# A change to a kernel

A Trainium2 kernel in Tile. Each change is traced through the code before it is run; then its result is given, and at the end why.

## The inputs

From the reference program:

~~~python
D_MODEL = 1024
BATCH = 1
SEQ = 1024
DEPTH = 1
N_META = 16
GRID_W = 64
EPS = 1e-6
MLA_HEADS = 8
MLA_NOPE = 128
MLA_ROPE = 64
MLA_V = 128
MLA_Q_RANK = 256
MLA_KV_RANK = 256
MLA_WIDTH = MLA_HEADS * MLA_V
ROPE_BASE = 10000.0
Q_BLOCK = 128
NA_HEADS = 16
NA_HEAD_DIM = 64
NA_WIDTH = NA_HEADS * NA_HEAD_DIM
NA_WIN_R = 8
NA_WIN_C = 16
D_INNER = MLA_WIDTH + NA_WIDTH
IN_SIZES = (MLA_Q_RANK, MLA_KV_RANK, MLA_ROPE, MLA_WIDTH, NA_WIDTH, NA_WIDTH, NA_WIDTH, NA_WIDTH)
D_IN_PROJ = sum(IN_SIZES)
kernel_name = "hybrid_mla_neighbourhood_attention_encoder_layer"
_drawn_inputs = setup_inputs
def setup_inputs(seed: int = 0) -> dict:
    key = jax.random.key(seed)
    ks = jax.random.split(key, 20)
    f32 = jnp.float32
    def nrm(k, shape, scale):
        return jax.random.normal(k, shape, f32) * scale
    def gain(k, shape):
        return 1.0 + 0.05 * jax.random.normal(k, shape, f32)
    return {
        "x": jax.random.normal(ks[0], (BATCH, SEQ, D_MODEL), f32),
        "meta_tokens": nrm(ks[1], (N_META, D_MODEL), 1.0),
        "norm_w": gain(ks[2], (DEPTH, D_MODEL)),
        "w_in": nrm(ks[3], (DEPTH, D_MODEL, D_IN_PROJ), D_MODEL ** -0.5),
        "q_lat_norm_w": gain(ks[4], (DEPTH, MLA_Q_RANK)),
        "kv_lat_norm_w": gain(ks[5], (DEPTH, MLA_KV_RANK)),
        "w_uq": nrm(ks[6], (DEPTH, MLA_Q_RANK, MLA_HEADS * (MLA_NOPE + MLA_ROPE)), MLA_Q_RANK ** -0.5),
        "w_ukv": nrm(ks[7], (DEPTH, MLA_KV_RANK, MLA_HEADS * (MLA_NOPE + MLA_V)), MLA_KV_RANK ** -0.5),
        "mla_qn_w": gain(ks[8], (DEPTH, MLA_NOPE)),
        "mla_qpe_w": gain(ks[9], (DEPTH, MLA_ROPE)),
        "mla_kn_w": gain(ks[10], (DEPTH, MLA_NOPE)),
        "mla_kpe_w": gain(ks[11], (DEPTH, MLA_ROPE)),
        "na_q_norm_w": gain(ks[12], (DEPTH, NA_HEAD_DIM)),
        "na_k_norm_w": gain(ks[13], (DEPTH, NA_HEAD_DIM)),
        "na_rel_bias": nrm(ks[14], (DEPTH, NA_HEADS, 2 * NA_WIN_R - 1, 2 * NA_WIN_C - 1), 0.5),
        "na_meta_bias": nrm(ks[15], (DEPTH, NA_HEADS, N_META), 0.5),
        "w_out": nrm(ks[16], (DEPTH, D_INNER, D_MODEL), D_INNER ** -0.5),
    }
def setup_inputs(seed=0):
    import zlib
    import numpy as np
    out = dict(_drawn_inputs(seed))
    spreads = {}
    factors = {'norm_w': 7.907,
     'q_lat_norm_w': 8.0,
     'kv_lat_norm_w': 8.0,
     'mla_qn_w': 8.0,
     'mla_qpe_w': 8.0,
     'mla_kn_w': 8.0,
     'mla_kpe_w': 8.0,
     'na_q_norm_w': 8.0,
     'na_k_norm_w': 8.0,
     'na_meta_bias': 5.907}
    for name, (base, spread) in spreads.items():
        noise = np.random.default_rng([zlib.crc32(name.encode()), seed]).standard_normal(out[name].shape)
        drawn = base * np.exp(spread * noise) if base else spread * noise
        out[name] = jnp.asarray(drawn.astype(out[name].dtype))
    for name, factor in factors.items():
        out[name] = (out[name] * factor).astype(out[name].dtype)
    return out
~~~

## The kernel

This version passes the check below. Parts that the changes do not touch are left out, as marked.

~~~python
from contextlib import ExitStack
import numpy as np
import concourse.bass as bass
import concourse.tile as tile
from concourse import mybir
from concourse._compat import with_exitstack
from concourse.masks import make_identity
F32 = mybir.dt.float32
F32R = mybir.dt.float32r
AF = mybir.ActivationFunctionType
ALU = mybir.AluOpType
AX = mybir.AxisListType
PSUM = bass.MemoryType.PSUM
DRAM = bass.MemoryType.DRAM
P = 128
D = 1024
NC = D // P
NT = 8
NM = 16
H = 8
NPAIR = 8
ROWS, COLS = 16, 64
# ... lines 23 to 28 left out
WI = 400
WE = 272
KS = 144
L = 1040
# ... lines 33 to 38 left out
def hybrid_layer(ctx, tc, x, meta, norm_w, w_na, w_g, w_lat, lat_w, w_uq, w_ukv, vec128, qpe_w, kpe_w,
                 na_w, rel_bias, meta_bias, w_out, c_rope, c_ropem, c_sel, c_rowmask, c_imask, out):
    nc = tc.nc
    ctx.enter_context(tc.manual_schedule(engines={mybir.EngineType.PE}))
    V, S, G, T = nc.vector, nc.scalar, nc.gpsimd, nc.tensor
    const = ctx.enter_context(tc.tile_pool(name="const", bufs=1))
    dram = ctx.enter_context(tc.tile_pool(name="dram", bufs=1, space=DRAM))
# ... lines 46 to 53 left out
    def load_bc(ap, n, name, pool=const):
        t = pool.tile([P, n], F32, name=name)
        nc.sync.dma_start(t, bass.AP(tensor=ap.tensor, offset=ap.offset, ap=[[0, P], [1, n]]))
        return t
    base_d = dram.tile([16, P, NB * ROWS], F32, name="base_d")
    g_d = dram.tile([16, P, D], F32, name="g_d")
    y_d = dram.tile([16, P, D], F32, name="y_d")
    small = ctx.enter_context(tc.tile_pool(name="small", bufs=6))
    def rstd(ss, n, cnt, np_=P):
        v = small.tile([P, n], F32, name="rs_v", tag=f"rs_v{n}")[:np_]
        y = small.tile([P, n], F32, name="rs_y", tag=f"rs_y{n}")[:np_]
        t = small.tile([P, n], F32, name="rs_t", tag=f"rs_t{n}")[:np_]
        if isinstance(cnt, float):
            G.tensor_scalar(v, ss, cnt, EPS, op0=ALU.mult, op1=ALU.add)
        else:
            G.tensor_tensor(v, ss, cnt[:np_], op=ALU.mult)
            G.tensor_scalar(v, v, EPS, None, op0=ALU.add)
        G.tensor_tensor(y, v, mhalf[:np_, :n], op=ALU.pow)
        G.tensor_tensor(t, y, y, op=ALU.mult)
        G.tensor_tensor(t, t, v, op=ALU.mult)
        G.tensor_scalar(t, t, -0.5, 1.5, op0=ALU.mult, op1=ALU.add)
        G.tensor_tensor(y, y, t, op=ALU.mult)
        return y
    def lo_of(dst, src, hi, eng=V):
        eng.tensor_tensor(dst, src, f(hi), op=ALU.subtract)
    def mm(o, l, r, start, stop):
# ... lines 80 to 88 stand in the diff
    hTl = hp.tile([P, NC, D], F32R, name="hTl")
    hM = hp.tile([P, NC, NM], F32R, name="hM")
    hMl = hp.tile([P, NC, NM], F32R, name="hMl")
    def bank(tag):
        return psA.tile([P, 512], F32, name=f"ps_{tag}", tag=tag)
    def h_of(t, lo):
# ... lines 95 to 110 stand in the diff
    def proj(acc, t, w, s0, s1, c0=0, c1=NC):
        for c in range(c0, c1):
            for a, b in ((0, 0), (0, 1), (1, 0)):
                mm(acc, h_of(t, a)[:, c, :], w[b](c)[:, s0:s1],
                   c == 0 and a == 0 and b == 0, c == NC - 1 and a == 1)
    gctx = ExitStack()
    gp = gctx.enter_context(tc.tile_pool(name="gp", bufs=2))
# ... lines 118 to 129 stand in the diff
        r = rstd(ss, 1, 1.0 / D, n)
        h = sp.tile([P, D], F32, name="h", bufs=3)[:n]
        V.scalar_tensor_tensor(h, xt, r[:, 0:1], nwb[:n], op0=ALU.mult, op1=ALU.mult)
        hn[t] = h
    def h_tr(t):
        n = P if t < NT else NM
        h = hn.pop(t)
        for hf in range(2):
            ps = bank("tr" if hf else "o").rearrange("p (c q) -> p c q", c=4)[:, :, :n]
            for c in range(4):
                tr(ps[:, c, :], h[:, (hf * 4 + c) * P:(hf * 4 + c + 1) * P])
            cs = slice(hf * 4, hf * 4 + 4)
            dh = hT[:, cs, t * P:(t + 1) * P] if t < NT else hM[:, cs, :]
            dl = hTl[:, cs, t * P:(t + 1) * P] if t < NT else hMl[:, cs, :]
            S.copy(dh, ps)
            lo_of(dl, ps, dh)
    def gate(blk, w, s0, hf):
        acc = bank("acc" if hf else "s")
        ts_ = slice(hf * 512, hf * 512 + 512)
        for c in range(NC):
            mm(acc, w[0](c)[:, s0:s0 + P], hT[:, c, ts_], c == 0, False)
            mm(acc, w[0](c)[:, s0:s0 + P], hTl[:, c, ts_], False, False)
            mm(acc, w[1](c)[:, s0:s0 + P], hT[:, c, ts_], False, c == NC - 1)
        th = gp.tile([P, 512], F32, name="th")
        S.activation(th, acc, AF.Tanh, scale=0.5)
# ... lines 155 to 170 stand in the diff
    gate(1, gw, P, 0)
    h_tr(6)
    h_tr(7)
    gate(2, gw, 2 * P, 0)
    h_tr(NT)
    for b in range(3):
        gate(b, gw, b * P, 1)
    sel = load(c_sel, [120, ROWS, P], "sel", sp1)
    selr = sp1.tile([120, ROWS, P], F32R, name="selr")
    S.copy(selr, sel)
    rmask = load(c_rowmask, [P, ROWS], "rmask", sp1)
    rb = sp1.tile([120, 16, NB], F32, name="rb")
# ... lines 183 to 185 left out
    rbh = sp1.tile([120, 16, NB], F32R, name="rbh")
    rbl = sp1.tile([120, 16, NB], F32R, name="rbl")
    S.copy(rbh, rb)
    lo_of(rbl, rb, rbh)
    base = sp1.tile([P, 16, NB, ROWS], F32, name="base")
    def bias_rows(rk):
        ps = bank("tr" if rk % 2 else "o")[:, :384].rearrange("p (h b) -> p h b", h=16)
# ... lines 193 to 195 left out
    for gr in range(1, 6):
        gw = g_load(gr)
# ... lines 198 to 210 left out
    np1 = nx.enter_context(tc.tile_pool(name="na1", bufs=1, reuse_waits="tile"))
    np2 = nx.enter_context(tc.tile_pool(name="na2", bufs=2, reuse_waits="tile"))
# ... lines 213 to 217 left out
    PT = {}
    for j in range(2):
        for k in ("hi", "lo"):
            PT[j, k] = np1.tile([P, 4 * 384], F32R, name=f"PT{j}{k}")
    st = {}
    def na_load(p):
        d = st[p] = {}
        d["w"] = w_load(lambda k: w_na[p, :, 2 * k:2 * k + 2, :], 384)
    def na_bias(p):
# ... lines 227 to 231 left out
        b7 = np2.tile([P, 2, WE], F32, name="b7", bufs=1)
        mb = metab[:, 2 * p:2 * p + 2, :]
        im = imask[:, None, :].to_broadcast([P, 2, WI])
        G.tensor_copy(b0[:, :, 0:128], bs[:, :, 128:256])
        G.tensor_copy(b0[:, :, 128:144], mb)
        G.tensor_copy(b0[:, :, 144:272], bs[:, :, 256:384])
        for o, bb, w in ((0, 0, 128), (144, 8, 128), (288, 16, 112)):
            G.tensor_tensor(bi[:, :, o:o + w], bs[:, :, bb * 16:bb * 16 + w], im[:, :, o:o + w], op=ALU.add)
        G.memset(bi[:, :, 128:144], NEG)
        G.tensor_copy(bi[:, :, 272:288], mb)
        G.tensor_copy(b7[:, :, 0:128], bs[:, :, 0:128])
        G.tensor_copy(b7[:, :, 128:144], mb)
        G.tensor_copy(b7[:, :, 144:272], bs[:, :, 128:256])
        d["bi"], d["b0"], d["b7"] = bi, b0, b7
    def v_split(dst, src, n):
        s2 = src.rearrange("p (j d) -> p j d", j=2)
        S.copy(dst[:n, 0:4:3, :], s2)
        lo_of(dst[:n, 1:3, :], s2, dst[:n, 0:4:3, :])
    def na_nat(src, n, width):
# ... lines 251 to 257 stand in the diff
        r = rstd(ss, g, 1.0 / 64, n)
        r3 = raw.rearrange("p (g d) -> p g d", g=g)
        V.tensor_tensor(r3, r3, r[:, :, None].to_broadcast([n, g, 64]), op=ALU.mult)
        return raw
    def kslot(d, k, t0, t1, meta_):
        a = d[k].rearrange("p (t k) -> p t k", k=KS)[:, t0:t1]
        return a[:, :, :NM] if meta_ else a[:, :, NM:]
    def na_meta(p):
        d = st[p]
        d["kT"] = np2.tile([P, NT * KS], F32R, name="kT")
        d["kTl"] = np2.tile([P, NT * KS], F32R, name="kTl")
        d["V"], d["q"], d["ql"], d["nat"] = {}, {}, {}, {}
        acc = bank("acc")
        proj(acc[:NM, :256], NT, d["w"], 128, 384)
        Vm = np2.tile([NM, 4, 64], F32R, name="Vm")
        v_split(Vm, acc[:NM, 128:256], NM)
        d["Vm"] = Vm
        d["natm"] = na_nat(acc[:NM, :128], NM, 128)
    def na_meta_tr(p):
        d = st[p]
        ps = bank("tr")
        tr(ps[:, :NM], d["natm"])
        pb = ps[:, None, :NM].to_broadcast([P, NT, NM])
        S.copy(kslot(d, "kT", 0, NT, True), pb)
        lo_of(kslot(d, "kTl", 0, NT, True), pb, kslot(d, "kT", 0, NT, True))
# ... lines 283 to 289 stand in the diff
        d = st[p]
        nat = d["nat"].pop(t)
        ps = bank("tr")
        tr(ps[:, :P], nat[:, :P])
        tr(ps[:, P:2 * P], nat[:, P:])
        qh = np2.tile([P, P], F32R, name="qh", bufs=4)
        ql = np2.tile([P, P], F32R, name="ql", bufs=4)
        kh, kl = kslot(d, "kT", t, t + 1, False)[:, 0], kslot(d, "kTl", t, t + 1, False)[:, 0]
        S.copy(kh, ps[:, P:2 * P])
        lo_of(kl, ps[:, P:2 * P], kh)
        S.activation(qh, ps[:, :P], AF.Copy, scale=qkwn)
        V.scalar_tensor_tensor(ql, ps[:, :P], qkwn, f(qh), op0=ALU.mult, op1=ALU.subtract)
        d["q"][t], d["ql"][t] = qh, ql
    def na_vp(p, t):
        d = st[p]
        vp = np2.tile([P, 4, 64], F32R, name="Vp", bufs=3)
        nc.sync.dma_start(f(vp[:NM]), f(d["Vm"]))
        nc.sync.dma_start(f(vp[NM:]), f(d["V"][t + 1][:112]))
# ... lines 308 to 310 left out
    def na_qk(p, t):
# ... lines 312 to 317 left out
        for j in range(2):
# ... lines 319 to 323 left out
            sb = np2.tile([P, WI], F32, name="s_sb", bufs=3)[:, :w]
# ... lines 325 to 331 left out
    def na_ptr(p, t, j):
        d = st[p]
        base_c = (t % 4) * 384
        sb = d["p", j]
        ps = bank("tr")
# ... lines 337 to 351 left out
    def na_pv(p, t):
# ... lines 353 to 378 left out
        if i == 3:
            y = np2.tile([P, 512], F32, name="y_na")
            for j in range(2):
                a, b = slice(64 * j, 64 * j + 64), slice(64 - 64 * j, 128 - 64 * j)
                S.copy(y[a], d["o"][j][b])
                V.tensor_tensor(y[a], y[a], d["o"][j][a], op=ALU.add)
            d["y"] = y
            gt = np2.tile([P, 512], F32, name="gt")
            nc.sync.dma_start(gt, g_d[8 + p, :, hf * 512:hf * 512 + 512])
            d["gt"] = gt
            r = small.tile([P, 4, 2], F32, name="nr", bufs=2)
            V.reciprocal(r, d["sum", hf])
            rw = np2.tile([P, 4, 2, 64], F32, name="nrw", bufs=1)
            V.tensor_copy(rw, r[:, :, :, None].to_broadcast([P, 4, 2, 64]))
            d["rw"] = rw
    def na_fin(p, hf):
        d = st[p]
        rp = bank("tr")
        for n in range(4):
            tr(rp[:, n * P:(n + 1) * P], d["rw"][:, n].rearrange("p a b -> p (a b)"))
        gt, y = d["gt"], d["y"]
# ... lines 400 to 418 stand in the diff
        if on(pr):
            proj(acc[:, :384], t, st[p]["w"], 0, 384, 0, 4)
        if on(b):
            na_pv(*divmod(b, NT))
        if on(a):
            na_ptr(*divmod(a, NT), 0)
        if on(pr):
            proj(acc[:, :384], t, st[p]["w"], 0, 384, 4, 6)
        if on(a):
# ... lines 428 to 443 stand in the diff
    lctx = ctx.enter_context(ExitStack())
    latp = lctx.enter_context(tc.tile_pool(name="latp", bufs=1, side="right", reuse_waits="tile"))
    mk = lctx.enter_context(tc.tile_pool(name="mk", bufs=2, side="right", reuse_waits="tile"))
    qlT = [latp.tile([P, 2, D], F32R, name=f"qlT{i}") for i in range(2)]
    klT = [latp.tile([P, 2, L], F32R, name=f"klT{i}") for i in range(2)]
    KH = latp.tile([P, L], F32R, name="KH")
    KL = latp.tile([P, L], F32R, name="KL")
    v128 = load(vec128, [P, 2], "v128", latp)
    qkw = latp.tile([P, 1], F32, name="qkw")
    V.tensor_tensor(qkw, v128[:, 0:1], v128[:, 1:2], op=ALU.mult)
    def rope_tab(dst, wb, cs, n, nt):
        for k in range(4):
            wi = (0, 1, 1, 0)[k]
            G.tensor_tensor(dst[:n, :nt, k, :], cs[:n, :nt, (0, 0, 2, 1)[k], :],
                            wb[:n, None, wi * 32:wi * 32 + 32].to_broadcast([n, nt, 32]), op=ALU.mult)
    def rope(dst, src, tab, n, nh):
        tmp = small.tile([P, nh, 64], F32, name="rope_t", tag=f"rope_t{nh}", bufs=2)[:n]
        tb = lambda k0, k1: tab[:, None, k0:k1, :].to_broadcast([n, nh, k1 - k0, 32])
        v4 = lambda a: a.rearrange("p h (k d) -> p h k d", d=32)
        G.tensor_tensor(v4(tmp)[:, :, 0:1, :], v4(src)[:, :, 1:2, :], tb(2, 3), op=ALU.mult)
        G.tensor_tensor(v4(tmp)[:, :, 1:2, :], v4(src)[:, :, 0:1, :], tb(3, 4), op=ALU.mult)
        G.tensor_tensor(v4(src), v4(src), tb(0, 2), op=ALU.mult)
        two = lambda a: a[:, :, None, :].to_broadcast([n, nh, 2, 64])
        G.tensor_tensor(dst, two(src), two(tmp), op=ALU.add)
    tabq = latp.tile([P, NT, 4, 32], F32, name="tabq")
    cnt = latp.tile([P, 2], F32, name="cnt")
    G.memset(cnt[:, 0:1], 1.0 / 256)
    G.memset(cnt[:, 1:2], 1.0 / 64)
    cq = latp.tile([P, 2, 2], F32, name="cq")
    G.memset(cq[:, :, 0:1], 1.0 / 128)
# ... lines 474 to 489 stand in the diff
        ts_ = slice(t * P, t * P + n)
        for c in range(2):
            mm(acc, lT[0][:, c, ts_], w[0][:, c, :], c == 0, False)
            mm(acc, lT[0][:, c, ts_], w[1][:, c, :], False, False)
            mm(acc, lT[1][:, c, ts_], w[0][:, c, :], False, c == 1)
    def kv_tile(h, t, bank):
        n = P if t < NT else NM
# ... lines 497 to 510 stand in the diff
        ps = bank("tr")[:, :n]
        tr(ps, st.pop(("kn", h, t)))
        kc = slice(t * P, t * P + n)
        kT = st["kT", h]
        S.copy(kT[0][:, kc], ps)
        lo_of(kT[1][:, kc], ps, kT[0][:, kc])
# ... lines 517 to 523 stand in the diff
        kpw = load_bc(kpe_w, 64, "kpw", l1)
        tabk = l1.tile([P, NT + 1, 4, 32], F32, name="tabk")
        rope_tab(tabk[:, NT:], kpw, csm, NM, 1)
        rope_tab(tabk, kpw, cs, P, NT)
        rope_tab(tabq, qpw, cs, P, NT)
        nats = {}
        def lat_nat(t, acc, q):
            n = P if t < NT else NM
            k = 1 if q else 2
            ss = small.tile([P, 2], F32, name="ssl")[:n, :k]
            sq = l2.tile([P, 320], F32, name="sql")[:n]
            S.activation(sq[:, :256], acc[:, :256], AF.Square, accum_out=ss[:, 0:1])
            if not q:
                S.activation(sq[:, 256:], acc[:, 256:], AF.Square, accum_out=ss[:, 1:2])
            r = rstd(ss, k, cnt[:, :k], n)
            nat = l2.tile([P, 320], F32, name="natl", bufs=3)[:n]
            V.tensor_scalar(nat[:, :256], acc[:, :256], r[:, 0:1], None, op0=ALU.mult)
            if not q:
                V.tensor_scalar(nat[:, 256:], acc[:, 256:], r[:, 1:2], None, op0=ALU.mult)
                kr = l2.tile([P, 1, 2, 64], F32, name="kr")[:n]
                rope(kr, nat[:, 256:].rearrange("p (h d) -> p h d", h=1), tabk[:n, t], n, 1)
                nats["r", t] = kr
            nats[q, t] = nat
        def lat_tr(t, q):
            n = P if t < NT else NM
            kc = slice(t * P, t * P + n)
            ps = bank("tr").rearrange("p (k n) -> p k n", k=4)[:, :, :n]
            nat = nats.pop((q, t))
            for k in range(2):
                tr(ps[:, k, :], nat[:, k * P:(k + 1) * P])
            if not q:
                tr(ps[:, 2, :], nats.pop(("r", t)).rearrange("p h k d -> p (h k d)"))
            dst = qlT if q else klT
            for k in range(2):
                w = lw[:, k + (0 if q else 2):][:, :1]
                S.activation(dst[0][:, k, kc], ps[:, k, :], AF.Copy, scale=w)
                V.scalar_tensor_tensor(dst[1][:, k, kc], ps[:, k, :], w, f(dst[0][:, k, kc]),
                                       op0=ALU.mult, op1=ALU.subtract)
            if not q:
# ... lines 563 to 603 stand in the diff
            s2 = sq.rearrange("p (h d) -> p h d", h=2)
            ss = small.tile([P, 2, 2], F32, name="mqss")
            V.tensor_reduce(ss[:, :, 0:1], s2[:, :, :P], axis=AX.X, op=ALU.add)
            V.tensor_reduce(ss[:, :, 1:2], s2[:, :, P:], axis=AX.X, op=ALU.add)
            r = rstd(ss.rearrange("p a b -> p (a b)"), 4, cq.rearrange("p a b -> p (a b)"))
# ... lines 609 to 615 stand in the diff
            raw, qr = st.pop(("qn", hp_, t))
            ps = mbank("tr").rearrange("p (k n) -> p k n", k=4)
# ... lines 618 to 624 stand in the diff
            lo_of(qs[64:, 2], ps[64:, 2:4, :], qs[64:, 2])
            st["q", hp_, t] = qs
        def m_qk(h, t, b):
            j = h % 2
            kT = st["kT", h]
            if b == 0:
                st["sb", h, t] = m2.tile([P, L], F32, name="m_sb", bufs=3)
                st["mx", h, t] = small.tile([P, 3], F32, name="mmx")
            qs = st["q", h // 2, t]
            c0, w = SB[b]
            s_ps = mbank("s")[:, :w]
            ks = slice(c0, c0 + w)
            mm(s_ps, qs[:, 0, j, :], kT[0][:, ks], True, False)
            mm(s_ps, qs[:, 0, j, :], kT[1][:, ks], False, False)
            mm(s_ps, qs[:, 1, j, :], kT[0][:, ks], False, False)
            mm(s_ps, qs[:, 2, j, :], KH[:, ks], False, False)
            mm(s_ps, qs[:, 2, j, :], KL[:, ks], False, True)
            V.tensor_scalar(st["sb", h, t][:, ks], s_ps, 1.0, LOW, op0=ALU.mult, op1=ALU.max,
                            accum_out=st["mx", h, t][:, b:b + 1])
        def m_exp(h, t):
            sb, mx = st["sb", h, t], st.pop(("mx", h, t))
            if t % 2 == 0:
                st["ms", h, t // 2] = small.tile([P, 2], F32, name="msum", bufs=3)
            nm = small.tile([P, 1], F32, name="mnm")
            nm2 = small.tile([P, 1], F32, name="mnm2")
            V.tensor_reduce(nm, mx, axis=AX.X, op=ALU.max)
            V.tensor_scalar(nm2, nm, -SCALE, None, op0=ALU.mult)
            S.activation(sb, sb, AF.Exp, scale=SCALE, bias=nm2, accum_out=st["ms", h, t // 2][:, t % 2:t % 2 + 1])
        def m_ptr(h, t, g):
            sb = st["sb", h, t]
            i = t % 2
            if i == 0 and g == 0:
# ... lines 657 to 674 stand in the diff
                st["o"] = mbank("o")[:, :256]
            o = st["o"]
            for k in range(k0, k1):
                n = P if k < NT else NM
                for a, b in ((0, 0), (0, 1), (1, 0)):
                    mm(o, Vt[:n, k, a, :], PTt[b][:n, k, :], k == 0 and a == 0 and b == 0, k == NT and a == 1)
            if k1 > NT:
                r = small.tile([P, 2], F32, name="mr", bufs=2)
                V.reciprocal(r, st.pop(("ms", h, blk)))
                rp = mbank("tr")[:, :256]
                for n in range(2):
                    tr(rp[:, n * P:(n + 1) * P], r[:, n:n + 1].to_broadcast([P, P]))
                qc = slice(blk * 256, blk * 256 + 256)
                gt = m2.tile([P, 256], F32, name="mgt")
                nc.sync.dma_start(gt, g_d[h, :, qc])
                V.tensor_tensor(gt, gt, rp, op=ALU.mult)
# ... lines 691 to 779 stand in the diff
    ang = np.arange(L, dtype=f32)[:, None] * inv[None, :].astype(f32)
    cos = np.cos(ang.astype(np.float64)).astype(f32)
    sin = np.sin(ang.astype(np.float64)).astype(f32)
    tab = np.stack([cos, sin, -sin], axis=1)
    real = tab[NM:].reshape(ROWS, COLS, 3, 32).transpose(1, 0, 2, 3).reshape(NT, P, 3, 32)
    c_rope = np.ascontiguousarray(real.transpose(1, 0, 2, 3))
    c_ropem = np.ascontiguousarray(tab[:NM].reshape(NM, 1, 3, 32))
    rq = np.arange(ROWS)
    r0 = np.clip(rq - WR // 2, 0, ROWS - WR)
# ... lines 789 to 809 left out
def _layout(a):
# ... lines 811 to 814 left out
    xs = a["x"][0].reshape(ROWS, COLS, D).transpose(1, 0, 2).reshape(ROWS * COLS, D)
    r = dict(
# ... lines 817 to 819 left out
        w_uq=a["w_uq"][0], w_ukv=a["w_ukv"][0],
# ... lines 821 to 830 left out
def kernel(**inputs):
# ... lines 832 to 836 left out
    for name in _ORDER:
        a = host[name]
        arrays[f"in_{name}_dram"] = a
        args.append(nc.dram_tensor(f"in_{name}_dram", a.shape, mybir.dt.from_np(a.dtype), kind="ExternalInput").ap())
    args.append(nc.dram_tensor("out_0_dram", (ROWS * COLS, D), F32, kind="ExternalOutput").ap())
# ... lines 842 to 846 left out
~~~

## The check

Each version is built for the chip and then run in the instruction-level simulator with its race detector on. The run must end, and the outputs must be finite and agree with the reference within bounds. A version can fail by a data race, a semaphore race, a deadlock, NaN or inf, wrong values, a read of memory that it has not written, or a refusal by the build. The simulator fills memory that was never written with NaN and refuses most reads of bytes that still belong to an earlier tile. Tile gives a tile its slot at its first write; tiles of one tag take their slots in the order in which the code first writes them, while other ready work may be reordered; a deadlock over slots is found when the kernel is built. The race detector takes semaphore waits and drains, with what follows from them, as order. Queue order serves between TensorE's matmuls and transposes, except in the row-tile case below; on another engine it does not order a compute instruction's write after an earlier compute instruction's read, whatever the distance. It also counts as data races, when nothing orders them, two engines on one PSUM bank and 32-partition quadrant, reads included; two matmuls from different row tiles of one tiling mode into one bank and quadrant; and two Pool instructions in which different Q7 cores both read or both write the same 16 partitions, the cores being counted from each operand's start partition. A wait on an engine's compute instruction covers its earlier compute instructions. Most reads of SBUF or PSUM bytes last written under another tensor's name are refused, padding included.

## Change 1, to the kernel above

~~~diff
--- before.py
+++ after.py
@@ -80,9 +80,9 @@
         T.matmul(o, lhsT=l, rhs=r, start=start, stop=stop, skip_group_check=True)
     def tr(o, i):
         T.transpose(out=o, in_=i, identity=ident[: i.shape[0], : i.shape[0]])
+    wp = ctx.enter_context(tc.tile_pool(name="wp", bufs=2))
     hctx = ctx.enter_context(ExitStack())
     hp = hctx.enter_context(tc.tile_pool(name="hp", bufs=1))
-    wp = hctx.enter_context(tc.tile_pool(name="wp", bufs=2))
     pctx = hctx.enter_context(ExitStack())
     psA = pctx.enter_context(tc.tile_pool(name="psA", bufs=2, space=PSUM))
     hT = hp.tile([P, NC, D], F32R, name="hT")
@@ -95,16 +95,19 @@
         if t == NT:
             return (hMl if lo else hM)
         return (hTl if lo else hT)[:, :, t * P:(t + 1) * P]
-    def w_load(src, width):
+    def w_split(src, width, engs=(G, G)):
+        wf = wp.tile([P, 2, 384], F32, name="wnf", bufs=2)[:, :, :width]
+        nc.sync.dma_start(wf, src)
+        wh = wp.tile([P, 2, 384], F32R, name="wnh", bufs=6)[:, :, :width]
+        wl = wp.tile([P, 2, 384], F32R, name="wnl", bufs=6)[:, :, :width]
+        S.copy(wh, wf)
+        for i in range(2):
+            lo_of(wl[:, i], wf[:, i], wh[:, i], engs[i])
+        return wh, wl
+    def w_load(src, width, engs=(G, G)):
         hi, lo = [], []
         for k in range(4):
-            wf = wp.tile([P, 2, 384], F32, name="wnf", bufs=2)[:, :, :width]
-            nc.sync.dma_start(wf, src(k))
-            wh = wp.tile([P, 2, 384], F32R, name="wnh", bufs=6)[:, :, :width]
-            wl = wp.tile([P, 2, 384], F32R, name="wnl", bufs=6)[:, :, :width]
-            S.copy(wh, wf)
-            for i in range(2):
-                lo_of(wl[:, i], wf[:, i], wh[:, i], G)
+            wh, wl = w_split(src(k), width, engs)
             hi.append(wh)
             lo.append(wl)
         return (lambda c: hi[c // 2][:, c % 2, :]), (lambda c: lo[c // 2][:, c % 2, :])
@@ -118,12 +121,14 @@
     sctx = ExitStack()
     sp = sctx.enter_context(tc.tile_pool(name="setup", bufs=2))
     sp1 = sctx.enter_context(tc.tile_pool(name="setup1", bufs=1))
-    nwb = load_bc(norm_w, D, "nwb", sp1)
-    hn = {}
+    hn, xs = {}, {}
+    def x_load(t):
+        n = P if t < NT else NM
+        xs[t] = sp.tile([P, D], F32, name="xt", bufs=4)[:n]
+        nc.sync.dma_start(xs[t], x[t * P:t * P + n, :] if t < NT else meta)
     def h_norm(t):
         n = P if t < NT else NM
-        xt = sp.tile([P, D], F32, name="xt", bufs=3)[:n]
-        nc.sync.dma_start(xt, x[t * P:t * P + n, :] if t < NT else meta)
+        xt = xs.pop(t)
         sq = sp.tile([P, D], F32, name="sq", bufs=1)[:n]
         ss = small.tile([P, 1], F32, name="ss1")[:n]
         S.activation(sq, xt, AF.Square, accum_out=ss)
@@ -155,16 +160,25 @@
         g2 = gp.tile([P, 512], F32, name="g2")
         V.scalar_tensor_tensor(g2, th, 1.0, acc, op0=ALU.add, op1=ALU.mult)
         nc.sync.dma_start(g_d[blk, :, ts_], g2)
-    def g_load(gr):
+    def g_load(gr, engs=(G, G)):
         w = min(384, 2048 - gr * 384)
-        return w_load(lambda k: w_g[:, 2 * k:2 * k + 2, gr * 384:gr * 384 + w], w)
+        return w_load(lambda k: w_g[:, 2 * k:2 * k + 2, gr * 384:gr * 384 + w], w, engs)
+    x_load(0)
+    x_load(1)
+    nwb = load_bc(norm_w, D, "nwb", sp1)
     h_norm(0)
-    gw = g_load(0)
-    for t in range(1, NT):
+    x_load(2)
+    h_norm(1)
+    x_load(3)
+    h_norm(2)
+    h_tr(0)
+    h_norm(3)
+    gw = g_load(0, (G, V))
+    for t in range(1, 4):
+        h_tr(t)
+    for t in range(4, NT + 1):
+        x_load(t)
         h_norm(t)
-    h_norm(NT)
-    for t in range(4):
-        h_tr(t)
     gate(0, gw, 0, 0)
     h_tr(4)
     h_tr(5)
@@ -251,7 +265,7 @@
         g = width // 64
         sq = np2.tile([P, 256], F32, name="sqn")[:n, :width]
         S.activation(sq, src, AF.Square)
-        raw = np2.tile([P, 256], F32, name="raw", bufs=3)[:n, :width]
+        raw = np2.tile([P, 256], F32, name="raw", bufs=4)[:n, :width]
         S.copy(raw, src)
         ss = small.tile([P, g], F32, name="ssn", tag=f"ssn{g}")[:n]
         V.tensor_reduce(ss, sq.rearrange("p (g d) -> p g d", g=g), axis=AX.X, op=ALU.add)
@@ -283,7 +297,7 @@
     def na_acc(p, t, acc):
         d = st[p]
         d["nat"][t] = na_nat(acc[:, :256], P, 256)
-        vt = np2.tile([P, 4, 64], F32R, name="Vt", bufs=7)
+        vt = np2.tile([P, 4, 64], F32R, name="Vt", bufs=8)
         v_split(vt, acc[:, 256:384], P)
         d["V"][t] = vt
     def na_tr(p, t):
@@ -400,19 +414,22 @@
         V.tensor_tensor(gt, gt, rp, op=ALU.mult)
         V.scalar_tensor_tensor(y, y, 0.5, gt, op0=ALU.mult, op1=ALU.mult)
         nc.sync.dma_start(y_d[8 + p, :, hf * 512:hf * 512 + 512], y)
-    LEAD = 4
+    LEAD = 5
     NSTEP = NPAIR * NT
     na_load(0)
     na_bias(0)
-    for g in range(-LEAD, NSTEP + 1):
+    for g in range(-LEAD, NSTEP + 2):
         a, b, pr = g, g - 1, g + LEAD
         on = lambda s: 0 <= s < NSTEP
         if on(pr):
             p, t = divmod(pr, NT)
             if t == 0:
                 na_meta(p)
-            if t == 3 and p + 1 < NPAIR:
-                na_load(p + 1)
+            if t == 3:
+                if p + 1 < NPAIR:
+                    na_load(p + 1)
+                else:
+                    wk = w_load(lambda k: w_lat[:, 2 * k:2 * k + 2, 256:576], 320)
             acc = bank("acc")
         if on(a):
             na_qk(*divmod(a, NT))
@@ -428,16 +445,16 @@
             na_ptr(*divmod(a, NT), 1)
         if on(pr):
             proj(acc[:, :384], t, st[p]["w"], 0, 384, 6, 8)
-        if on(pr - 1):
-            na_tr(*divmod(pr - 1, NT))
+        if on(pr - 2):
+            na_tr(*divmod(pr - 2, NT))
         if on(pr):
             na_acc(p, t, acc)
-            if t == 0:
+            if t == 1:
                 na_meta_tr(p)
             if t == 7 and p + 1 < NPAIR:
                 na_bias(p + 1)
-        if on(b) and b % 4 == 3:
-            na_fin(b // NT, b % NT // 4)
+        if on(b - 1) and (b - 1) % 4 == 3:
+            na_fin((b - 1) // NT, (b - 1) % NT // 4)
         if on(a + 1) and not edge((a + 1) % NT):
             na_vp(*divmod(a + 1, NT))
     nx.close()
@@ -474,16 +491,11 @@
     G.memset(cq[:, :, 1:2], 1.0 / 64)
     lw = load(lat_w, [P, 4], "lw", latp)
     st = {}
-    def split2(pool, src, width, name, bufs):
-        wf = pool.tile([P, 2, width], F32, name=name + "f", bufs=1)
-        nc.sync.dma_start(wf, src)
-        wh = pool.tile([P, 2, width], F32R, name=name + "h", bufs=bufs)
-        wl = pool.tile([P, 2, width], F32R, name=name + "l", bufs=bufs)
-        S.copy(wh, wf)
-        lo_of(wl, wf, wh, G)
-        return wh, wl
     def kv_load(h):
-        st["ukv", h] = split2(mk, w_ukv[:, h * 256:h * 256 + 256].rearrange("(c p) n -> p c n", p=P), 256, "ukv", 2)
+        st["ukv", h] = w_split(w_ukv[:, h * 256:h * 256 + 256].rearrange("(c p) n -> p c n", p=P), 256)
+    def q_load(hp_):
+        st["uq", hp_] = w_split(w_uq[:, hp_ * 384:hp_ * 384 + 384].rearrange("(c p) n -> p c n", p=P), 384)
+    def kv_alloc(h):
         st["kT", h] = [mk.tile([P, L], F32R, name=f"mkT{i}") for i in range(2)]
         st["V", h] = mk.tile([P, NT + 1, 2, P], F32R, name="mV")
     def lat_proj(acc, lT, t, w, n):
@@ -497,14 +509,15 @@
         acc = bank("acc")[:n, :256]
         lat_proj(acc, klT, t, st["ukv", h], n)
         vt = st["V", h][:n, t]
+        kn = mk.tile([P, P], F32, name="mkn", bufs=5)[:n]
+        S.copy(kn, acc[:, :P])
+        S.copy(vt[:, 0, :], acc[:, P:])
+        lo_of(vt[:, 1, :], acc[:, P:], vt[:, 0, :])
         sq = mk.tile([P, P], F32, name="msq")[:n, :P]
         ss = small.tile([P, 1], F32, name="mss")[:n]
-        S.activation(sq, acc[:, :P], AF.Square, accum_out=ss)
-        S.copy(vt[:, 0, :], acc[:, P:])
-        lo_of(vt[:, 1, :], acc[:, P:], vt[:, 0, :])
+        S.activation(sq, kn, AF.Square, accum_out=ss)
         r = rstd(ss, 1, 1.0 / 128, n)
-        kn = mk.tile([P, P], F32, name="mkn")[:n]
-        S.activation(kn, acc[:, :P], AF.Copy, scale=r[:, 0:1])
+        V.tensor_scalar(kn, kn, r[:, 0:1], None, op0=ALU.mult)
         st["kn", h, t] = kn
     def kv_tr(h, t, bank):
         n = P if t < NT else NM
@@ -517,7 +530,7 @@
     with ExitStack() as lx:
         l1 = lx.enter_context(tc.tile_pool(name="lat1", bufs=1, reuse_waits="tile"))
         l2 = lx.enter_context(tc.tile_pool(name="lat2", bufs=2, reuse_waits="tile"))
-        wk = w_load(lambda k: w_lat[:, 2 * k:2 * k + 2, 256:576], 320)
+        wq = w_load(lambda k: w_lat[:, 2 * k:2 * k + 2, 0:256], 256)
         cs = load(c_rope, [P, NT, 3, 32], "cs", l1)
         csm = load(c_ropem, [NM, 1, 3, 32], "csm", l1)
         qpw = load_bc(qpe_w, 64, "qpw", l1)
@@ -563,41 +576,57 @@
                 S.copy(KH[:, kc], ps[:, 2, :])
                 lo_of(KL[:, kc], ps[:, 2, :], KH[:, kc])
         kv_load(0)
+        kv_alloc(0)
         order = [NT] + list(range(NT))
-        for i in range(NT + 2):
-            if i <= NT:
-                t = order[i]
-                n = P if t < NT else NM
-                acc = bank("acc")[:n, :320]
-                proj(acc, t, wk, 0, 320)
-                lat_nat(t, acc, False)
-            if i:
-                lat_tr(order[i - 1], False)
-        wq = w_load(lambda k: w_lat[:, 2 * k:2 * k + 2, 0:256], 256)
+        for i in range(NT + 1):
+            t = order[i]
+            acc = bank("acc")[:P if t < NT else NM, :320]
+            proj(acc, t, wk, 0, 320)
+            lat_nat(t, acc, False)
+            if i >= 2:
+                lat_tr(order[i - 2], False)
+        q_load(0)
+        kv_load(1)
         for i in range(NT + 2):
             if i < NT:
                 acc = bank("s")[:, :256]
                 proj(acc, i, wq, 0, 256)
                 lat_nat(i, acc, True)
-            if i <= NT:
-                kv_tile(0, i, bank)
-            if 1 <= i:
-                kv_tr(0, i - 1, bank)
-            if 1 <= i <= NT:
-                lat_tr(i - 1, True)
+            if i < 2:
+                lat_tr(order[NT - 1 + i], False)
+            else:
+                for t in ((0, 1), (2,), (3,), (4,), (5,), (6, 7), (8,), ())[i - 2]:
+                    kv_tile(0, t, bank)
+            if i >= 4:
+                for t in ((0, 1), (2,), (3,), (4,), (5,), (6, 7))[i - 4]:
+                    kv_tr(0, t, bank)
+            if i >= 2:
+                lat_tr(i - 2, True)
+        kv_tr(0, 8, bank)
     hctx.close()
+    mqp = ctx.enter_context(tc.tile_pool(name="mqp", bufs=10, reuse_waits="tile"))
+    def y_tiles():
+        hl = []
+        for i in range(2):
+            hl.append([mqp.tile([P, 6, P], F32R, name=f"ymq{i}{k}", tag="mq") for k in range(3)])
+        return hl
+    def y_split(hl, t, pool, tag, bufs):
+        for k, (a, b) in enumerate(((0, 6), (6, 12), (12, 16))):
+            yf = pool.tile([P, 6, P], F32, name="yf", tag=tag, bufs=bufs)[:, :b - a]
+            nc.sync.dma_start(yf, y_d[a:b, :, t * P:(t + 1) * P].rearrange("k p n -> p k n"))
+            S.copy(hl[0][k][:, :b - a], yf)
+            lo_of(hl[1][k][:, :b - a], yf, hl[0][k][:, :b - a])
+        return [lambda k, i=i: hl[i][k // 6][:, k % 6, :] for i in range(2)]
     with ExitStack() as mx_:
         m2 = mx_.enter_context(tc.tile_pool(name="m2", bufs=2, reuse_waits="tile"))
         mps = mx_.enter_context(tc.tile_pool(name="mps", bufs=2, space=PSUM, reuse_waits="tile"))
         def mbank(tag):
-            return mps.tile([P, 512], F32, name=f"mps_{tag}", tag=tag, bufs={"s": 3, "o": 1}.get(tag, 2))
-        def q_load(hp_):
-            st["uq", hp_] = split2(m2, w_uq[:, hp_ * 384:hp_ * 384 + 384].rearrange("(c p) n -> p c n", p=P), 384, "uq", 1)
+            return mps.tile([P, 512], F32, name=f"mps_{tag}", tag=tag, bufs={"tr": 3, "o": 1, "acc": 1, "s": 3}.get(tag, 2))
         def q_tile(hp_, t):
             acc = mbank("acc")[:, :384]
             lat_proj(acc, qlT, t, st["uq", hp_], P)
             a2 = acc.rearrange("p (h d) -> p h d", h=2)
-            raw = m2.tile([P, 2, 192], F32, name="mqraw")
+            raw = m2.tile([P, 2, 192], F32, name="mqraw", bufs=3)
             S.copy(raw, a2)
             sq = m2.tile([P, 384], F32, name="mqsq", bufs=1)
             S.activation(sq, raw.rearrange("p h d -> p (h d)"), AF.Square)
@@ -609,7 +638,7 @@
             r = r.rearrange("p (a b) -> p a b", a=2)
             V.tensor_tensor(raw[:, :, P:], raw[:, :, P:], r[:, :, 1:2].to_broadcast([P, 2, 64]), op=ALU.mult)
             V.tensor_tensor(raw[:, :, :P], raw[:, :, :P], r[:, :, 0:1].to_broadcast([P, 2, P]), op=ALU.mult)
-            qr = m2.tile([P, 2, 2, 64], F32, name="mqr")
+            qr = m2.tile([P, 2, 2, 64], F32, name="mqr", bufs=3)
             rope(qr, raw[:, :, P:], tabq[:, t], P, 2)
             st["qn", hp_, t] = raw, qr
         def q_tr(hp_, t):
@@ -618,7 +647,7 @@
             for j in range(2):
                 tr(ps[:, j, :], raw[:, j, :P])
                 tr(ps[:, 2 + j, :], qr[:, j].rearrange("p k d -> p (k d)"))
-            qs = m2.tile([P, 3, 2, P], F32R, name="mq", bufs=10)
+            qs = mqp.tile([P, 3, 2, P], F32R, name="mq")
             S.activation(qs[:, 0], ps[:, 0:2, :], AF.Copy, scale=qkw)
             V.scalar_tensor_tensor(qs[:, 1], ps[:, 0:2, :], qkw, f(qs[:, 0]), op0=ALU.mult, op1=ALU.subtract)
             S.copy(qs[:, 2], ps[:, 2:4, :])
@@ -657,18 +686,19 @@
                 st["PT", h, t // 2] = [m2.tile([P, NT + 1, 2 * P], F32R, name=f"mPT{k}") for k in range(2)]
             PTt = st["PT", h, t // 2]
             qc = slice(i * P, (i + 1) * P)
-            if g < 2:
-                ps = mbank("tr").rearrange("p (k n) -> p k n", k=4)
-                for k in range(4):
-                    tr(ps[:, k, :], sb[:, (4 * g + k) * P:(4 * g + k + 1) * P])
-                dh, dl = (PTt[k][:, 4 * g:4 * g + 4, qc] for k in range(2))
-            else:
-                ps = mbank("tr")[:NM, :P]
-                tr(ps, sb[:, D:])
-                dh, dl = (PTt[k][:NM, NT, qc] for k in range(2))
-                del st["sb", h, t]
+            ps = mbank("tr").rearrange("p (k n) -> p k n", k=4)
+            for k in range(4):
+                tr(ps[:, k, :], sb[:, (4 * g + k) * P:(4 * g + k + 1) * P])
+            dh, dl = (PTt[k][:, 4 * g:4 * g + 4, qc] for k in range(2))
             S.copy(dh, ps)
             lo_of(dl, ps, dh)
+        def m_ptm(h, blk):
+            ps = mbank("tr")[:NM, :2 * P]
+            for i in range(2):
+                tr(ps[:, i * P:(i + 1) * P], st.pop(("sb", h, 2 * blk + i))[:, D:])
+            PTt = st["PT", h, blk]
+            S.copy(PTt[0][:NM, NT], ps)
+            lo_of(PTt[1][:NM, NT], ps, PTt[0][:NM, NT])
         def m_pv(h, blk, k0, k1):
             Vt, PTt = st["V", h], st["PT", h, blk]
             if k0 == 0:
@@ -691,89 +721,109 @@
                 y = m2.tile([P, 256], F32, name="m_y")
                 V.scalar_tensor_tensor(y, o, 0.5, gt, op0=ALU.mult, op1=ALU.mult)
                 nc.sync.dma_start(y_d[h, :, qc], y)
-        q_load(0)
         for t in range(4):
             q_tile(0, t)
-            if t:
-                q_tr(0, t - 1)
-        pend_kv, pend_q = [], [(0, 3)]
+            if t > 1:
+                q_tr(0, t - 2)
+        pend = [([], [(0, 2)]), ([], [(0, 3)])]
         NS = H * NT
-        for s in range(NS + 3):
+        wo, yT = {}, {}
+        for s in range(NS + 2):
             cur = s < NS
             h, t = divmod(s, NT)
+            if cur and t == 2 and h + 2 < H:
+                kv_load(h + 2)
+                if h % 2 == 0:
+                    q_load(h // 2 + 1)
             if cur and t == 0:
                 if h + 1 < H:
-                    kv_load(h + 1)
-                    if h % 2:
-                        q_load(h // 2 + 1)
+                    kv_alloc(h + 1)
             kv_now, q_now = [], []
+            if s == NS - 7:
+                for k in range(3):
+                    pieces = [w_split(w_out[k * P:(k + 1) * P, n * 512:n * 512 + 512].rearrange("p (c n) -> p c n", c=2), 256)
+                              for n in range(2)]
+                    wo[k] = [[pieces[n][i] for n in range(2)] for i in range(2)]
+            if s == NS - 2:
+                yT[0] = y_split(y_tiles(), 0, m2, "m_sb", 3)
             if cur and h + 1 < H:
-                kv_now = [(h + 1, k) for k in ((0,), (1,), (2,), (3,), (4,), (5, 6), (7, 8), ())[t]]
+                kv_now = [(h + 1, k) for k in ((), (), (0, 1), (2, 3), (4, 5), (6, 7, 8), (), ())[t]]
                 if h % 2:
                     q_now = [(h // 2 + 1, t)]
             if s < 4:
                 q_now = [(0, s + 4)]
             prev = divmod(s - 1, NT) if 0 <= s - 1 < NS else None
+            pend_kv, pend_q = pend.pop(0)
+            kvl = list(kv_now)
             for b in range(3):
                 if cur:
                     m_qk(h, t, b)
-                if prev:
-                    m_ptr(*prev, b)
+                if kvl:
+                    kv_tile(*kvl.pop(0), mbank)
             if cur:
                 m_exp(h, t)
-            if s >= 2 and s % 2 == 0 and (s - 2) // 2 < NS // 2:
-                hh, bb = divmod((s - 2) // 2, NT // 2)
-                m_pv(hh, bb, 0, 5)
-            if s >= 3 and s % 2 == 1 and (s - 3) // 2 < NS // 2:
-                hh, bb = divmod((s - 3) // 2, NT // 2)
-                m_pv(hh, bb, 5, 9)
-            for x_ in pend_kv:
-                kv_tr(*x_, mbank)
-            for x_ in pend_q:
-                q_tr(*x_)
-            for x_ in kv_now:
-                kv_tile(*x_, mbank)
-            for x_ in q_now:
-                q_tile(*x_)
-            pend_kv, pend_q = kv_now, q_now
+            def trs():
+                for x_ in pend_kv:
+                    kv_tr(*x_, mbank)
+                for x_ in pend_q:
+                    q_tr(*x_)
+            if prev:
+                m_ptr(*prev, 0)
+            if s % 2 == 1:
+                if s >= 3:
+                    m_pv(*divmod((s - 3) // 2, NT // 2), 4, 9)
+                if prev:
+                    m_ptr(*prev, 1)
+                for x_ in q_now:
+                    q_tile(*x_)
+                trs()
+            else:
+                for x_ in q_now:
+                    q_tile(*x_)
+                if prev:
+                    m_ptr(*prev, 1)
+                trs()
+                if s >= 2:
+                    m_pv(*divmod((s - 2) // 2, NT // 2), 0, 4)
+                    m_ptm(*divmod((s - 2) // 2, NT // 2))
+            pend.append((kv_now, q_now))
     lctx.close()
     with ExitStack() as ox:
         o1 = ox.enter_context(tc.tile_pool(name="o1", bufs=1, reuse_waits="tile"))
         o2 = ox.enter_context(tc.tile_pool(name="o2", bufs=2, reuse_waits="tile"))
-        ops = ox.enter_context(tc.tile_pool(name="ops", bufs=4, space=PSUM, reuse_waits="tile"))
-        wh, wl = [], []
-        yh, yl = {}, {}
+        ops = ox.enter_context(tc.tile_pool(name="ops", bufs=8, space=PSUM, reuse_waits="tile"))
         def y_load(t):
-            yf = o2.tile([P, 16, P], F32, name="yf", bufs=1)
-            nc.sync.dma_start(yf, y_d[:, :, t * P:(t + 1) * P].rearrange("k p n -> p k n"))
-            yh[t] = o2.tile([P, 16, P], F32R, name="yh")
-            yl[t] = o2.tile([P, 16, P], F32R, name="yl")
-            S.copy(yh[t], yf)
-            lo_of(yl[t], yf, yh[t])
-        y_load(0)
-        for k in range(16):
-            wf = o2.tile([P, D], F32, name="wof")
+            hl = y_tiles() if t % 2 == 0 else [[o2.tile([P, 6, P], F32R, name=f"yo{i}{k}", bufs=1) for k in range(3)]
+                                               for i in range(2)]
+            yT[t] = y_split(hl, t, o2, "yf", 2)
+        def out_mm(t, k):
+            for a, b in ((0, 0), (0, 1), (1, 0)):
+                for n in range(2):
+                    mm(accs[t][n], yT[t][a](k), wo[k][b][n], k == 0 and a == 0 and b == 0, k == 15 and a == 1)
+        def out_end(t):
+            xt = o2.tile([P, D], F32, name="xo", bufs=1)
+            nc.sync.dma_start(xt, x[t * P:(t + 1) * P, :])
+            for n in range(2):
+                ns = slice(n * 512, n * 512 + 512)
+                V.tensor_tensor(xt[:, ns], accs[t][n], xt[:, ns], op=ALU.add)
+                nc.sync.dma_start(out[t * P:(t + 1) * P, ns], xt[:, ns])
+        y_load(1)
+        for k in range(3, 16):
+            wf = o2.tile([P, D], F32, name="wof", bufs=3)
             nc.sync.dma_start(wf, w_out[k * P:(k + 1) * P, :])
             a = o1.tile([P, D], F32R, name=f"woh{k}")
             b = o1.tile([P, D], F32R, name=f"wol{k}")
             S.copy(a, wf)
-            lo_of(b, wf, a)
-            wh.append(a)
-            wl.append(b)
+            lo_of(b, wf, a, G if k % 3 == 0 else V)
+            wo[k] = [(w[:, :512], w[:, 512:]) for w in (a, b)]
+        accs = {}
         for t in range(NT):
-            if t + 1 < NT:
-                y_load(t + 1)
-            xt = o2.tile([P, D], F32, name="xo", bufs=1)
-            nc.sync.dma_start(xt, x[t * P:(t + 1) * P, :])
-            accs = [ops.tile([P, 512], F32, name="oacc") for _ in range(2)]
+            accs[t] = [ops.tile([P, 512], F32, name="oacc") for _ in range(2)]
             for k in range(16):
-                for a, b in ((yh, wh), (yh, wl), (yl, wh)):
-                    for n in range(2):
-                        mm(accs[n], a[t][:, k, :], b[k][:, n * 512:n * 512 + 512],
-                           k == 0 and a is yh and b is wh, k == 15 and a is yl)
-            for n in range(2):
-                V.tensor_tensor(xt[:, n * 512:n * 512 + 512], accs[n], xt[:, n * 512:n * 512 + 512], op=ALU.add)
-            nc.sync.dma_start(out[t * P:(t + 1) * P, :], xt)
+                out_mm(t, k)
+            out_end(t)
+            if t + 2 < NT:
+                y_load(t + 2)
 def _tables():
     f32 = np.float32
     inv = f32(10000.0) ** (-(np.arange(0, 64, 2, dtype=f32) / f32(64)))
~~~

### Trace

1. Hunks in order.
 - `wp` moves from `hctx` to `ctx`. `w_split` is factored out: `wnf` has 2 slots, `wnh` and `wnl` 6 each.
 - `xt` gets 4 slots, and the setup order changes.
 - `raw` gets 4 slots and `Vt` 8. `LEAD` is 5, `na_tr` lags by two, and `na_meta_tr` and `na_fin` come one step later. `wk` loads at p = 7, t = 3.
 - `split2` goes, `kv_alloc` is split from `kv_load`, and `mkn` gets `bufs=5`. `kn` is now the first copy out of `acc`.
 - The latent loops use new lags. `mqp` is new, and the `mbank` counts are tr 3, o 1, acc 1, s 3.
 - `mqraw` and `mqr` get 3 slots, and `m_ptm` is new.
 - The MLA loop uses a two-deep `pend`, and `kv_tile` moves between the `m_qk` calls.
 - The output phase preloads `wo[0..2]`, splits `y` into pieces and has 8 accumulators.

2. Setup. Does any `xs[t]` get read before its load? `x_load(0)` to `x_load(3)` each precede their `h_norm`, and t = 4..8 call `x_load(t)` just before. For `h` with 3 slots, `h_norm(0,1,2)`, `h_tr(0)`, `h_norm(3)` leaves 1, 2, 3 live. After `h_tr(1..3)`, the loop writes h 4 to 8 before `gate(0, ...)`. The `h` of t = 7 needs the slot of 4, freed by `h_tr(4)` after `gate(0, gw, 0, 0)`. That gate needs only columns 0 to 511 of `hT` and `hTl`, and `gw`, all ready, so TensorE gets there.

3. NA lag. `na_tr(pr-2)` pops `nat` two steps late. `na_acc` at pr comes after it, so `raw` 256-wide tiles in flight are two, plus `natm`, within 4. `na_meta_tr` runs at t = 1, and `na_qk` of that pair's first tile is at a = pr - 5. The last `na_fin` needs b - 1 = 63, so g = 65, and the range ends at `NSTEP + 2` = 66, exclusive. `Vt` grows by one with `LEAD`; the `na_pv` and `na_vp` lines that decide its full lifetime are partly left out.

4. `wp` slots. `wk` takes 4 and `wq` 4, then ukv0, uq0, ukv1. wq pieces 2 and 3 wait for wk pieces, which end with the first latent loop; that loop needs only `wk`. ukv0 and uq0 take the other two wk slots. ukv1 waits for a wq piece, freed at i = 7, and is first used at s = 2. Later, `kv_load(h+2)` and `q_load` at t = 2 find earlier weights finished. At s = 57 the six `w_split` pieces need all six slots; the last users, ukv7 (s = 50..53) and uq3 (s = 40..47), are issued before. No cycle comes from this tag.

5. Latent `mkn`. Tiles are written at i = 2: 0, 1; i = 3: 2; i = 4: 3; i = 5: 4; i = 6: 5; i = 7: 6, 7; i = 8: 8. Transposes run at i = 4: 0, 1; i = 5: 2; i = 6: 3; i = 7: 4. Just before the transposes at i = 4, tiles 0 to 3 are live; at i = 7, 4 to 7. Four of five slots is the peak.

6. Is the same `mkn` count enough in the MLA loop? `pend` starts with two entries. Each step does `pend.pop(0)` and later `pend.append((kv_now, q_now))`, so `kv_tr` runs two steps after `kv_tile`. For h = 0, the tuple `((), (), (0, 1), (2, 3), (4, 5), (6, 7, 8), (), ())[t]` gives:
 - s = 2: tiles 0, 1. The pop returns the entry of s = 0, with no kv.
 - s = 3: tiles 2, 3. The pop returns that of s = 1, with no kv.
 - s = 4: tiles 4, 5, then `trs()` transposes 0, 1.
 - s = 5: tiles 6, 7, 8, then `trs()` transposes 2, 3.

7. s = 4. Before `trs()`, kn 0 to 4 fill five slots. The `S.copy(kn, acc[:, :P])` of tile 5 waits for kn 0. Does TensorE still reach `kv_tr(1, 0)`? The step has no q tile (`s < 4` is false, h even). After `kv_tile(1, 5)` come `m_qk` b = 2 on tag s, `m_ptr(0, 3, 0)` and `m_ptr(0, 3, 1)` on tag tr, then `trs()`. None needs tag acc. kn 0 is read by `kv_tr`, the slot frees and tile 5 proceeds. This step survives.

8. s = 5. Kn 0 and 1 are free; 2, 3, 4, 5 are live. The TensorE order is `m_qk` b = 0, `kv_tile(1, 6)`, `m_qk` b = 1, `kv_tile(1, 7)`, `m_qk` b = 2, `kv_tile(1, 8)`, then `m_ptr(0, 4, 0)`, `m_pv`, `m_ptr(0, 4, 1)` and `trs()`.
 - Tile 6 takes the fifth slot.
 - Tile 7 needs a sixth. Its `S.copy(kn, ...)` cannot write until kn 2 is released, and kn 2's last reader is the `tr(ps, st.pop(("kn", h, t)))` in `kv_tr(1, 2)`, inside `trs()`.
 - Tile 8's matmuls write `bank("acc")`, and mbank's acc count is now 1. That bank holds tile 7's acc, which `S.copy(kn, acc[:, :P])` must read before release.
 - So tile 8's matmuls wait for tile 7's copy, the copy waits for kn 2, and kn 2 waits for `kv_tr(1, 2)`, which stands behind tile 8's matmuls.

9. Can another order break the cycle? `tc.manual_schedule(engines={mybir.EngineType.PE})` keeps TensorE in program order, and the transposes belong to TensorE. Reordering on ScalarE or VectorE frees nothing, because kn 2's missing reader is a TensorE instruction. Could the normalised kn be a different tile? `V.tensor_scalar(kn, kn, ...)` is in place, so the slot spans copy to transpose. Could the 16-row tile 8 avoid the bank? It is the same tag, and a tile takes a slot whole. The cycle closes.

10. Odd heads would meet it one step sooner. At s = 12, tile 5 waits for kn 0, while `q_tile(1, 4)` needs acc ahead of `trs()`. The same kind of cycle.

11. Remaining places. PSUM: 3 + 1 + 1 + 3 = 8 banks. `mqraw` at s = 0: tiles 2, 3, 4 are live before `q_tr(0, 2)`, which fits 3. `m_ptm` writes rows `[:NM, NT]` after `m_pv(…, 0, 4)` and before `m_pv(…, 4, 9)` reads them. `yT[0]` at s = 62 reads `y_d` blocks of t = 0, stored for every head long before; the DRAM tile carries the dependency.

12. Space. The output phase sums to 43008 + 30720 + 106496 + 18432 + 6144 + 4096 + 12288 = 221184 bytes plus `const` and `small`. The old latent phase held 218468 plus the same two, so growth over a fitting peak is 2716 bytes. The exact total cannot be formed, since some `const` lines are left out. This is a possible refusal, not a shown one.

13. Weighing. The space question is open but modest. The slot cycle at s = 5 follows from printed counts (5 `mkn` slots against 7 wanted, one acc bank, fixed TensorE order) and holds on every schedule. It should be found while slots are assigned at build. The forecast is a deadlock.

Verdict before the run: it deadlocks (chance of passing: 5 in 100).

### Result

The version deadlocked.

~~~text
DeadlockException: Deadlock detected!
Tile mgt_11452 (needed by I-11453, InstDMACopy from kernel.py::719) is waiting for a slot of tag 'mgt' (without tag= or offset=, a tile's tag is its name) of pool 'm2' (bufs=2); all of that tag's slots are held by mgt_11117, mgt_11274.
Tile wnh_13414 (needed by I-13416, InstTensorCopy from kernel.py::103) is waiting for a slot of tag 'wnh' (without tag= or offset=, a tile's tag is its name) of pool 'wp' (bufs=6); all of that tag's slots are held by wnh_10538, wnh_10545, wnh_11499, wnh_12557, wnh_12564, wnh_9562.
Tile wnf_14477 (needed by I-14478, InstDMACopy from kernel.py::100) is waiting for a slot of tag 'wnf' (without tag= or offset=, a tile's tag is its name) of pool 'wp' (bufs=2); all of that tag's slots are held by wnf_13412, wnf_14470.
Tile mkn_11035 (needed by I-11036, InstTensorCopy from kernel.py::513) is waiting for a slot of tag 'mkn' (without tag= or offset=, a tile's tag is its name) of pool 'mk' (bufs=5); all of that tag's slots are held by mkn_10717, mkn_10748, mkn_10877, mkn_10908, mkn_11004.
Tile mps_acc_11059 (needed by I-11060, InstMatmult from kernel.py::80) is waiting for a slot of tag 'acc' of pool 'mps' (bufs=1); all of that tag's slots are held by mps_acc_11028.
If the tiles on a line above must be live at the same time, raise bufs= for their tag or give some of them another tag.
  line 892, in kernel: with tile.TileContext(nc, schedule_with_timeline_sim=True) as tc:
~~~

## Trying a fix

Steps 6 to 9 found it: `mkn_11035` finds all five `mkn` slots held, and `mps_acc_11059` the one `acc` bank by `mps_acc_11028`, at s = 5. The repair puts the due `kv_tr` calls ahead of the step's `kv_tile` calls; step 10's odd-head case closes likewise.

~~~diff
--- before.py
+++ after.py
@@ -755,4 +755,6 @@
             prev = divmod(s - 1, NT) if 0 <= s - 1 < NS else None
             pend_kv, pend_q = pend.pop(0)
+            for x_ in pend_kv:
+                kv_tr(*x_, mbank)
             kvl = list(kv_now)
             for b in range(3):
@@ -764,6 +766,4 @@
                 m_exp(h, t)
             def trs():
-                for x_ in pend_kv:
-                    kv_tr(*x_, mbank)
                 for x_ in pend_q:
                     q_tr(*x_)
~~~

At s = 5 the transposes of tiles 2 and 3 now precede tiles 6, 7 and 8, so 4 and 5 plus those three fill exactly five slots. At s = 4 the count is four, and odd heads match. No byte of SBUF is added, where seven slots would cost 1024. The count leaves no spare. The risk is what the deadlock hid: the `w_out` pieces as three-dimensional matmul operands, or a race. Chance of passing: 76 in 100.

The patched version passed the check.

The pass confirms that the early `kv_tr` calls remove the cycle and that the version's space total fits; the patched version was not run on a chip. It keeps the two-step lag in steps, but the due `kv_tr` calls no longer stand behind the step's `m_qk` and `m_ptr` calls. The reorder was not the only repair: by count `bufs=7` for `mkn` would also serve, at 1024 bytes more (not run).

## Why change 1 failed

The deciding rule comes from the code and the message: a slot frees only after its tile's last use, here a read, and that use may not stand behind an instruction that waits for the slot, directly or through a bank held by a blocked copy. `manual_schedule` fixes that order on TensorE. Before the change, `kv_tr` came one step after `kv_tile` and ahead of the new `kv_tile` calls, with two `acc` banks.

On a chip. The build stops while the instructions are being ordered, so no program exists and nothing reaches a chip.

The trace in hindsight. The forecast of a deadlock was right. Step 8 decided it, using the counts of step 6, and step 9 closed the cycle through the fixed TensorE order.

Step 12 is false in "The old latent phase held 218468": the printed tiles, each slot padded to 32 bytes, sum to 218528, so the growth is 2656 bytes, not 2716. Its output total of 221184 recounts correctly. The patched version leaves every pool as it was and passed, so the space doubt is settled.

Step 11 is loose in "stored for every head long before": head 7's block 0 is stored at s = 59, three steps before s = 62. The named `y_d` dependency still closes that doubt.

Step 10's cycle at s = 12 recounts as real but was never reached; in the patched version tiles 0 and 1 are transposed before tile 5 arrives. Step 3 left the `Vt` lifetime to left-out lines, and the pass found no fault there.

To carry over. When a change moves the reader of a tile later, moves the writers of its tag earlier or takes slots from a tag, walk the fixed TensorE order and count the live tiles of each tag at the fullest step. Check that the instruction that frees a slot does not stand behind one that needs it, directly or through a bank held by a blocked copy.
